# A change to a kernel

A Trainium2 kernel in Tile. Each change is traced through the code before it is run; then its result is given, and at the end why.

## The inputs

From the reference program:

~~~python
D_MODEL = 1024
BATCH = 1
SEQ = 512
DEPTH = 2
HEAD_DIM = 64
A_GROUPS = ((128, 1), (512, 4), (2048, 16))
A_HEADS_PER_GROUP = 4
A_HEADS = A_HEADS_PER_GROUP * len(A_GROUPS)
A_WIDTH = A_HEADS * HEAD_DIM
B_HEADS = D_MODEL // HEAD_DIM
B_WIDTH = B_HEADS * HEAD_DIM
N_A = DEPTH // 2
N_B = DEPTH - N_A
D_FF = 2816
CONV_W = 3
ROPE_DIM = HEAD_DIM // 4
ROPE_THETA = 500000.0
BLK = 128
EPS = 1e-6
NEG = -1e30
kernel_name = "yoco_dilated_fox_convffn_trunk"
_drawn_inputs = setup_inputs
def setup_inputs(seed: int = 0) -> dict:
    key = jax.random.key(seed)
    ks = jax.random.split(key, 14)
    def nrm(k, shape, fan_in):
        return jax.random.normal(k, shape, jnp.float32) * fan_in ** -0.5
    return {
        "x": jax.random.normal(ks[0], (BATCH, SEQ, D_MODEL), jnp.float32),
        "norm_gains": 1.0 + 0.05 * jax.random.normal(ks[1], (DEPTH, 4, D_MODEL), jnp.float32),
        "w_qkv_a": nrm(ks[2], (N_A, D_MODEL, 3 * A_WIDTH), D_MODEL),
        "w_o_a": nrm(ks[3], (N_A, A_WIDTH, D_MODEL), A_WIDTH),
        "w_q_b": nrm(ks[4], (N_B, D_MODEL, B_WIDTH), D_MODEL),
        "w_o_b": nrm(ks[5], (N_B, B_WIDTH, D_MODEL), B_WIDTH),
        "kv_norm": 1.0 + 0.05 * jax.random.normal(ks[6], (D_MODEL,), jnp.float32),
        "w_kvf": nrm(ks[7], (D_MODEL, 2 * B_WIDTH + B_HEADS), D_MODEL),
        "b_f": 3.0 + 0.5 * jax.random.normal(ks[8], (B_HEADS,), jnp.float32),
        "w_up": nrm(ks[9], (DEPTH, D_MODEL, 2 * D_FF), D_MODEL),
        "conv_w": nrm(ks[10], (DEPTH, CONV_W, 2 * D_FF), CONV_W),
        "conv_b": 0.01 * jax.random.normal(ks[11], (DEPTH, 2 * D_FF), jnp.float32),
        "w_down": nrm(ks[12], (DEPTH, D_FF, D_MODEL), D_FF),
    }
def setup_inputs(seed=0):
    import zlib
    import numpy as np
    out = dict(_drawn_inputs(seed))
    spreads = {}
    factors = {'conv_b': 4.734}
    for name, (base, spread) in spreads.items():
        noise = np.random.default_rng([zlib.crc32(name.encode()), seed]).standard_normal(out[name].shape)
        drawn = base * np.exp(spread * noise) if base else spread * noise
        out[name] = __import__('jax').numpy.asarray(drawn.astype(out[name].dtype))
    for name, factor in factors.items():
        out[name] = (out[name] * factor).astype(out[name].dtype)
    return out
~~~

## The kernel

This version passes the check below. Parts that the changes do not touch are left out, as marked.

~~~python
from contextlib import ExitStack
from itertools import chain
import concourse.bass as bass
import concourse.tile as tile
from concourse import mybir
from concourse.masks import make_identity
from concourse._compat import with_exitstack
F32 = mybir.dt.float32
F32R = mybir.dt.float32r
BF16 = mybir.dt.bfloat16
AF = mybir.ActivationFunctionType
ALU = mybir.AluOpType
D = 1024
T = 512
# ... lines 15 to 20 left out
NEG = -1e30
BIG = 3.0e38
PAIRS = range(2, 10)
ND = NF // 2
LAST = 3
class Weights:
# ... lines 27 to 33 stand in the diff
        while self.n_dma < min(n, len(self.pieces)):
            raw = self.new_raw(self.n_dma)
            for dst, src in self.pieces[self.n_dma](raw):
                self.nc.sync.dma_start(dst, src)
            self.raw[self.n_dma] = raw
            self.n_dma += 1
    def high(self, minus=False, copy=None):
# ... lines 41 to 46 stand in the diff
            else:
                for i, g in enumerate(scales):
                    s = slice(i * 1024 // len(scales), (i + 1) * 1024 // len(scales))
                    self.nc.scalar.activation(pair[:, 0, s], raw[:, s], AF.Identity, scale=g)
            self.half_done.append((raw, pair))
            if minus:
                self.minus()
    def minus(self):
        raw, pair = self.half_done[-1]
        self.nc.scalar.activation(pair[:, 1], raw, AF.Copy, scale=-1.0)
    def low(self):
        if self.half_done:
            raw, pair = self.half_done.pop()
            scales = self.scales.get(self.n_split)
            if scales is None:
                self.nc.vector.tensor_tensor(pair[:, 1], raw, pair[:, 0].bitcast(F32), ALU.subtract)
            else:
                for i, g in enumerate(scales):
                    s = slice(i * 1024 // len(scales), (i + 1) * 1024 // len(scales))
                    self.nc.vector.scalar_tensor_tensor(pair[:, 1, s], raw[:, s], g, pair[:, 0, s].bitcast(F32),
                                                        ALU.mult, ALU.subtract)
            self.ready[self.n_split] = (pair[:, 0], pair[:, 1])
            self.n_split += 1
    def take(self, k):
        self.load(self.n_split + k + self.ahead_dma)
        raws = [self.raw.pop(self.n_split + i) for i in range(k)]
        self.n_split += k
        return raws
    def low_added(self):
        if self.half_done:
            raw, pair = self.half_done.pop()
# ... lines 78 to 80 left out
    def high_added(self):
        self.high(True)
        self.low_added()
    def split(self, n):
        while self.n_split < min(n, len(self.pieces)):
            self.high()
            self.low()
    def get(self):
        self.n_get += 1
        self.split(self.n_get + self.ahead - 1)
        return self.ready.pop(self.n_get - 1)
@with_exitstack
def trunk_kernel(ctx, tc, x, norm_gains, w_qkv_a, w_o_a, w_q_b, w_o_b, kv_norm, w_kvf, b_f,
                 w_up, conv_w, conv_b, w_down, rope, out):
    nc = tc.nc
    act, dve, pool, pe, sp = nc.scalar, nc.vector, nc.gpsimd, nc.tensor, nc.sync
    cst = ctx.enter_context(tc.tile_pool(name="cst", bufs=1))
    p8 = ctx.enter_context(tc.tile_pool(name="p8", bufs=16))
# ... lines 99 to 102 left out
    def t8(shape, dt=F32, name="t8"):
        return p8.tile(shape, dt, tag="t8", name=name)
    def t4(shape, dt=F32, name="t4"):
        return p4.tile(shape, dt, tag="t4", name=name)
    def t2(shape, dt=F32, name="t2"):
        return p2.tile(shape, dt, tag="t2", name=name)
# ... lines 109 to 113 left out
    def cols(w, k0, nk, c0, nc_):
        return w[k0 * 128:(k0 + nk) * 128, c0:c0 + nc_].rearrange("(k p) c -> p k c", p=128)
    wqkv = w_qkv_a[0]
    pieces = []
    def add(f):
        pieces.append(f)
    for g in range(3):
# ... lines 121 to 126 left out
        if g == 0:
            for s in range(2):
                add(lambda raw, s=s: [(raw.rearrange("p (k c) -> p k c", k=4),
                                       cols(wqkv, 4 * s, 4, 1536, 256))])
    for s in range(4):
        add(lambda raw, s=s: [(raw.rearrange("p (k c) -> p k c", k=2), cols(wqkv, 2 * s, 2, 1792, 512))])
    def add_rows(w, chunks):
        for kc in chunks:
            add(lambda raw, kc=kc: [(raw, w[kc * 128:(kc + 1) * 128, :])])
    def add_cols(w, c):
        add(lambda raw, c=c: [(raw.rearrange("p (k c) -> p k c", k=8), cols(w, 0, 8, c, 128))])
    dT = [tc.dram_tile([ND, 128, 2048], F32, name=f"dT{l}") for l in range(2)]
    def add_ffn(l):
        for c in range(NF):
            if c // 2 not in PAIRS:
                add_cols(w_up[l], c * 128)
                add_cols(w_up[l], DFF + c * 128)
            elif c % 2 == 0:
                for c0, k0 in ((0, 0), (DFF, 0), (DFF, 4), (0, 4)):
                    add(lambda raw, c=c0 + c * 128, k0=k0: [(raw.rearrange("p (k c) -> p k c", k=4),
                                                             cols(w_up[l], k0, 4, c, 256))])
        for j in range(ND):
            add(lambda raw, j=j: [(raw[:, 0:512], w_down[l][j * 256:j * 256 + 128, 0:512]),
                                  (raw[:, 512:1024], dT[l][j, :, 0:512])])
            add(lambda raw, j=j: [(raw, dT[l][j, :, 512:1536])])
# ... lines 152 to 181 stand in the diff
    early = []
    def new_raw(n):
        if n >= 6:
            return t4([128, 1024], name="wraw")
        if n % 2 == 0:
# ... lines 187 to 192 stand in the diff
        s = slice(i * 512, (i + 1) * 512)
        for b in blocks:
            sp.dma_start(h[:, b, s], xv[b * 128:(b + 1) * 128, s])
    def load_gain(src, name):
        t = t4([128, D], name=name)
        sp.dma_start(t, bass.AP(tensor=src.tensor, offset=src.offset, ap=[[0, 128], [1, D]]))
# ... lines 199 to 204 left out
    zero = t2([128, 512], BF16, name="zero")
# ... lines 206 to 212 left out
    rt4 = t4([128, 4, 256], name="rope")
# ... lines 214 to 237 left out
    same = cst.tile([128, 4], F32, name="same")
# ... lines 239 to 247 left out
    def mm3(o, ah, al, bh, bl, first, last, shared=False):
        pe.matmul(o, ah, bh, start=first, stop=False, skip_group_check=shared)
        pe.matmul(o, ah, bl, start=False, stop=False, skip_group_check=shared)
        pe.matmul(o, al, bh, start=False, stop=last, skip_group_check=shared)
# ... lines 252 to 282 left out
    class Mix:
        def __init__(self, gain):
            self.gain, self.st = gain, {}
        def half(self, b, n, hf, o):
            self.part(b, n, o, H2[hf], n == 1)
        def part(self, b, n, o, s, last):
# ... lines 289 to 300 left out
        def add(self, b, parts=(slice(0, D),), done=None):
            _, m, sd, _ = self.st.pop(b)
            r = small(1, "rs")
            dve.reciprocal(r, sd)
            for s in parts:
                dve.scalar_tensor_tensor(h[:, b, s], m[:, s], r, h[:, b, s], ALU.mult, ALU.add)
                if done is not None:
                    done(s)
    def new_xT(name):
        hi = [t8([128, 4, T], F32R, name=f"{name}h{i}") for i in range(2)]
        lo = [t8([128, 4, T], F32R, name=f"{name}l{i}") for i in range(2)]
        return hi, lo
    def transpose_in(b, xn, xT, between=None):
# ... lines 314 to 320 left out
        for i, pt in enumerate(pts):
            if i and between is not None:
                between()
            hi, lo = xT[0][i], xT[1][i]
# ... lines 325 to 328 left out
    def feat_mm(w, xT, o, s):
        wh, wl = (t.rearrange("p (k c) -> p k c", k=8) for t in w)
        for kc in range(KD):
            bh, bl = xs(xT, kc, s)
            mm3(o[:, s], wh[:, kc, :], wl[:, kc, :], bh, bl, kc == 0, kc == KD - 1)
    ALL, LO, HI = slice(0, 512), slice(0, 256), slice(256, 512)
    class Proj:
        def __init__(self, KC, R, get_act):
            self.KC, self.R, self.get_act = KC, R, get_act
            self.w, self.banks, self.done = {}, {}, set()
        def weight(self, kc):
            while len(self.w) <= kc:
                self.w[len(self.w)] = W.get()
            return self.w[kc]
        def step(self, kc, b, hf):
            ah, al = self.get_act(kc)
            w = self.weight(kc)
            s = slice(b * 128, b * 128 + 128)
            if kc == 0:
                self.banks[b, hf] = bank([128, 512], name="acc")
            mm3(self.banks[b, hf], ah[:, s], al[:, s], w[0][:, H2[hf]], w[1][:, H2[hf]], kc == 0, kc == self.KC - 1)
# ... lines 350 to 354 left out
        def finish(self, bd, ahead, hook=None):
            n = self.KC - self.R
            if hook is None:
                for kc in range(n):
                    for b in range(NB):
                        self.both(kc, b)
                    self.w[kc] = None
# ... lines 362 to 369 stand in the diff
                for hf in range(2):
                    for i in range(self.R):
                        if b == 0 and hf == 0:
                            W.ahead = ahead + self.R - i
                        self.step(n + i, b, hf)
                    bd.half(b, hf, hf, self.banks[b, hf])
            W.ahead = 4
    class Boundary:
        order = (0, 1, 2, 3)
        narrow = False
        def __init__(self, gain_mix, gain_next, name):
            self.mix, self.gain_next, self.name = Mix(gain_mix), gain_next, name
            self.xn, self.r = {}, {}
            self.xT = None
        def half(self, i, n, hf, o):
            b = self.order[i]
            self.mix.half(b, n, hf, o)
            if n == 0:
                if i >= 2:
                    self.transpose(self.order[i - 2])
                if i >= 1:
                    self.norm(self.order[i - 1])
# ... lines 392 to 395 left out
        def norm(self, b):
            self.r[b] = (rstd_halves if b == self.order[3] else rstd_h)(b)
            self.xn[b] = normed(b, self.r[b], by_half(self.gain_next))
        def transpose(self, b):
            if self.xT is None:
                self.xT = new_xT(self.name)
            transpose_in(b, self.xn.pop(b), self.xT)
    class SharedBoundary(Boundary):
        order = (2, 3, 0, 1)
        def __init__(self, gain_mix, gains, name):
            super().__init__(gain_mix, None, name)
            self.gains = gains
        def half(self, i, n, hf, o):
            b = self.order[i]
            self.mix.half(b, n, hf, o)
            if (i, n) == (3, 0):
                self.transpose(self.order[1], lambda: self.norm(self.order[2]))
            elif n == 0 and i >= 1:
                self.norm(self.order[i - 1])
            if n == 1:
                self.mix.add(b)
            if (i, n) == (2, 1):
                self.transpose(self.order[0])
        def norm(self, b):
            self.r[b] = rstd_h(b)
            self.xn[b] = xn = t4([128, D], name="xn")
            dve.tensor_scalar(xn, h[:, b, :], self.r[b], None, ALU.mult)
        def transpose(self, b, later=None):
            if self.xT is None:
# ... lines 425 to 431 stand in the diff
                pt = bank([128, 4, 128], name="xt_ps")
                for k in range(4):
                    pe.transpose(pt[:, k, :], xn[:, (4 * i + k) * 128:(4 * i + k + 1) * 128], ident)
                xf = self.X[i][:, :, s]
                dve.tensor_tensor(xf, pt, self.gains[:, 4 * i:4 * i + 4, None].to_broadcast([128, 4, 128]), ALU.mult)
                pts.append(pt)
                xfs.append(xf)
            for i, xf in enumerate(xfs):
                hi, lo = self.xT[0][i][:, :, s], self.xT[1][i][:, :, s]
                act.copy(hi, xf)
                dve.tensor_tensor(lo, xf, hi.bitcast(F32), ALU.subtract)
            if later is not None:
                later()
            for i, pt in enumerate(pts):
# ... lines 446 to 473 stand in the diff
            act.activation(hi, n, AF.Identity, scale=g)
            dve.scalar_tensor_tensor(lo, n, g, hi.bitcast(F32), ALU.mult, ALU.subtract)
    class Final:
        order = (2, 3, 0, 1)
        narrow = True
        def __init__(self, gain_mix):
            self.mix = Mix(gain_mix)
        def out(self, b, parts=H2):
            self.mix.add(b, parts, lambda s: sp.dma_start(outv[b * 128:(b + 1) * 128, s], h[:, b, s]))
        def half(self, i, n, hf, o):
            self.mix.half(self.order[i], n, hf, o)
            if n and i < 2:
                self.out(self.order[i])
        def part(self, b, n, o, c0):
            self.mix.part(b, n, o, slice(c0, c0 + o.shape[-1]), n == 2)
            if n == 0:
                self.out(self.order[2])
            if n == 2:
                self.out(b, (slice(0, 256), slice(256, 640), slice(640, D)))
    def first_products(bd, n):
        bd.norm(3)
        outs = [bank([128, T], name="first") for _ in range(n)]
# ... lines 496 to 521 left out
    def down_sums(pairs, place, queue, lag, behind, steps=False):
        live, n = [], len(pairs)
        def store(i):
            l, j = pairs[i]
            for q, t in enumerate(live[i]):
                queue.dma_start(dT[l][j, :, q * 1024:q * 1024 + 1024], t)
        for i in range(n + lag + behind):
            if i < n:
                l, j = pairs[i]
                a, b = place()
                live.append((a, b))
                r = w_down[l][j * 256:j * 256 + 256, :].rearrange("(c p) d -> c p d", p=128)
                sp.dma_start(a, r[0])
                sp.dma_start(b[:, 0:512], r[1, :, 512:1024])
                sp.dma_start(b[:, 512:1024], r[1, :, 0:512])
            single = steps and i - lag == n - 1
            if single:
                store(i - lag - behind)
            if 0 <= i - lag < n:
                a, b = live[i - lag]
                a0, a1, b0, b1 = a[:, 0:512], a[:, 512:1024], b[:, 0:512], b[:, 512:1024]
                for o, p, m in ((a0, a1, a0), (a1, b0, a1), (b0, b0, a0), (b1, b1, b0)):
                    dve.tensor_tensor(o, p, m, ALU.subtract)
                    if single and o is not b1:
                        yield
            if i >= lag + behind and not single:
                store(i - lag - behind)
            yield
    def in_one():
        t = t8([128, 2, 1024], name="dsums")
        return t[:, 0], t[:, 1]
    def in_two():
        return [t4([128, 1024], name="dsums") for _ in range(2)]
    def ffn(l, bd, cp, nxt, ahead):
# ... lines 556 to 558 left out
        def biased(c, banks):
            bb = t4([128, 2, T], name="bb")
            for s, ch in ((0, c), (1, NF + c)):
                act.activation(bb[:, s, :], banks[s], AF.Identity, bias=cp[:, 3, ch:ch + 1],
                               scale=cp[:, 2, ch:ch + 1])
# ... lines 564 to 569 left out
        def taps(c, banks, between=None):
            bb = t4([128, 2, T], name="bb")
            for s, ch in ((0, c), (1, NF + c)):
                act.activation(bb[:, s, :], banks[s], AF.Identity, bias=cp[:, 3, ch:ch + 1],
                               scale=cp[:, 2, ch:ch + 1])
# ... lines 575 to 592 left out
        xT = None
# ... lines 594 to 614 left out
        def grab(more):
            W.load(W.n_split + 1)
            raw = W.raw.pop(W.n_split)
# ... lines 618 to 620 left out
        def prepare(p):
            first = p == PAIRS[0]
            def high(a, raw):
                w[a] = t8([128, 2, 1024], F32R, name="w")
                act.copy(w[a][:, 0], raw)
                W2[p, a] = w[a].rearrange("p s (k c) -> p s k c", k=4)
            def low(a, raw, engine=dve):
                engine.tensor_tensor(w[a][:, 1], raw, w[a][:, 0].bitcast(F32), ALU.subtract)
            def added(a, raw):
# ... lines 630 to 681 left out
        acts, one, two, raws, later2 = {}, {}, {}, {}, {}
# ... lines 683 to 728 left out
        def product_of(o, a, q, w, c, bp, first=False):
            s = slice(q * 256 + bp * 128, q * 256 + bp * 128 + 128)
            mm3(o, a[0][:, s], a[1][:, s], w[0][:, c], w[1][:, c], first, False, True)
        def mul_one(j, bp):
            wa, wb, ac = [(t[:, 0], t[:, 1]) for t in one[j]]
# ... lines 734 to 747 left out
        def p_11(j, bp, part=slice(0, 512)):
# ... lines 749 to 759 left out
        def down(nxt, ahead):
# ... lines 761 to 788 left out
            last = range(ND - LAST, ND)
# ... lines 790 to 830 left out
        def up(w, o, kcs):
            wh, wl = (t.rearrange("p (k c) -> p k c", k=8) for t in w)
# ... lines 833 to 836 left out
        first = first_products(bd, 3)
        xT = bd.xT
        first.append(bank([128, T], name="first"))
# ... lines 840 to 842 left out
        for _ in range(2):
# ... lines 844 to 848 left out
        W.ahead = 1
        steps = prepare(PAIRS[0])
        before = None
# ... lines 852 to 867 left out
        x11, x21, x22 = [(xT[0][i], xT[1][i], s) for i, s in ((0, LO), (1, LO), (1, HI))]
# ... lines 869 to 878 left out
        def keep_first(banks):
            s1 = t2([128, 2, 256], name="csum")
# ... lines 881 to 891 left out
        s1 = keep_first(banks)
        for p in PAIRS:
# ... lines 894 to 898 left out
            def sums(dst, os, src):
                for q in range(2):
                    dve.tensor_tensor(dst[q] if isinstance(dst, list) else dst[:, q], os[q], src[:, q], ALU.add)
# ... lines 902 to 943 left out
            if p + 1 in PAIRS:
                banks, s1 = later, keep_first(later)
        for _ in steps:
# ... lines 947 to 962 left out
        before = NF - 2, banks
# ... lines 964 to 974 left out
        W.ahead = 4
    st0 = sml.tile([128, 4, 8], F32, tag="st0", name="st0", bufs=1)
    st = sml.tile([128, 3, 4, 8], F32, tag="st", name="st", bufs=1)
    xT = new_xT("xa")
# ... lines 979 to 1028 left out
    def softmax(g, b, hd, s, mask, p):
        keep = st[:, g, b] if g else st0[:, b]
# ... lines 1031 to 1037 left out
    def scores(g, *blocks):
        q, todo = qkT[g], []
# ... lines 1040 to 1098 left out
        for _ in range(2):
# ... lines 1100 to 1113 left out
        fac.append(t4([128, 2, T], name="ow"))
# ... lines 1115 to 1132 left out
    OT = {}
# ... lines 1134 to 1139 left out
    def combine(g, pr):
# ... lines 1141 to 1143 left out
        hi, lo = (OT[g][:, part, pr, :] for part in range(2))
        if g:
            t = t.rearrange("p (r l) -> p r l", r=4)
            hi, lo = (a.rearrange("p (l r) -> p r l", r=4) for a in (hi, lo))
        act.copy(hi, t)
        dve.tensor_tensor(lo, t, hi.bitcast(F32), ALU.subtract)
    def v_proj0(between):
        banks = []
        ws = [[t.rearrange("p (k c) -> p k c", k=4) for t in W.get()] for _ in range(2)]
        for b in range(4):
            if b % 2 == 0:
                banks.append(bank([128, 2, 256], name="v_ps"))
            for kc in range(KD):
                wh, wl = ws[kc // 4]
# ... lines 1158 to 1169 left out
    L = later
    W.ahead = 1
# ... lines 1172 to 1206 left out
        for kc in kcs:
# ... lines 1208 to 1210 left out
    W.ready[0] = (w0[:, 0], w0[:, 1])
    W.n_split = 1
# ... lines 1213 to 1235 left out
    reorder(pool.tensor_copy, 0, 1, parts=(0,))
# ... lines 1237 to 1262 left out
    reorder(pool.tensor_copy, 0, 1, parts=(1,))
# ... lines 1264 to 1266 left out
    W.ahead = 4
    qk_post(0, 3, qk_banks[3])
    reorder(pool.tensor_copy, 2, 3, parts=(1,))
    W.split(9)
    factors_in()
    reorder(act.copy, 2, 3, parts=(0,))
    sums = down_sums([(1, 6), (1, 7)], in_two, sp, 1, 3)
    next(sums)
    def wide_proj(g, name, post, between, sums=range(4)):
        banks = [bank([128, T], name=name) for _ in range(4)]
        for s in range(4):
            w = W.get()
            wh, wl = (t.rearrange("p (k c) -> p k c", k=2) for t in w)
# ... lines 1280 to 1309 left out
    W.ahead = 3
# ... lines 1311 to 1334 left out
    grow = t2([16, 128], name="g_rows")
    sp.dma_start(grow[0:8, :], kv_norm.rearrange("(k p) -> k p", p=128))
    sp.dma_start(grow[8:16, :], norm_gains[1, 0].rearrange("(k p) -> k p", p=128))
    gcol = sml.tile([128, 16], F32, tag="gcol", name="gcol", bufs=1)
    cp = []
    def late():
        cp.append(conv_columns(rows))
        pg = bank([128, 16], name="g_ps")
# ... lines 1343 to 1348 stand in the diff
    wfp = sml.tile([128, 8, 48], F32R, tag="wfp", name="wfp", bufs=1)
    dve.memset(wfp[:, :, 16:32].bitcast(F32), 0.0)
    dve.tensor_copy(wfp[:, :, 0:16], wf)
    dve.tensor_tensor(wfp[:, :, 32:48], wf, wfp[:, :, 0:16].bitcast(F32), ALU.subtract)
    bfc = sml.tile([16, 1], F32, tag="bfc", name="bfc", bufs=1)
    sp.dma_start(bfc, b_f.rearrange("(p o) -> p o", o=1))
    bd2 = SharedBoundary(load_gain(norm_gains[0, 3], "gain03"), gcol, "xk")
    ffn(0, bd, cp[0], bd2, 4)
    kst = {}
    def keep_keys(c, o):
        if c % 2 == 0:
            kst[c // 2] = t8([128, 2, 2, T], F32R, name=f"kst{c // 2}")
        k = kst[c // 2][:, c % 2]
        act.copy(k[:, 0], o)
# ... lines 1363 to 1369 stand in the diff
        fo = bank([48, T], name="f_ps")
        for kc in range(KD):
            for part in range(2):
                pe.matmul(fo, wfp[:, kc, :], xs(bd2.xT, kc, ALL)[part], start=kc + part == 0,
                          stop=kc + part == KD)
        z = t2([16, T], name="z")
        act.activation(z, fo[0:16], AF.Identity, bias=bfc)
        dve.tensor_tensor(z, fo[32:48], z, ALU.add)
        yield
        u = t2([16, T], name="u")
        e = t2([16, T], name="e")
        dve.tensor_scalar(u, z, -1.0, None, ALU.mult)
        dve.tensor_tensor(u, u, z, ALU.min)
        act.activation(e, u, AF.Exp)
        yield
        dve.tensor_scalar(u, e, 1.0, None, ALU.add)
        dve.scalar_tensor_tensor(e, u, -1.0, e, ALU.add, ALU.subtract)
        dve.tensor_scalar(z, z, 0.0, None, ALU.min)
        lg = t2([16, T], name="lg")
        act.activation(lg, u, AF.Ln)
        dve.reciprocal(u, u)
        yield
        dve.tensor_tensor(e, e, u, ALU.mult)
        dve.tensor_tensor(lg, lg, e, ALU.subtract)
        dve.tensor_tensor(z, z, lg, ALU.subtract)
        dve.memset(u, 1.0)
        yield
# ... lines 1397 to 1430 stand in the diff
                    kc = 2 * p + k
# ... lines 1432 to 1461 stand in the diff
        if j < 8:
            bia[j, i] = t = t4([128, 2, T], name="bias")
            m = (i + 1) * 128
            s = cd[i, 2 * j:2 * j + 2, :m]
            sp.dma_start(t[:, :, :m], bass.AP(tensor=s.tensor, offset=s.offset, ap=[[0, 128], [T, 2], [1, m]]))
    qT = {}
    qps = {}
    def q_part(j, i):
        if j >= 8:
            return
        if i == 0:
            qps[j] = (bank([128, T], name="q_ps"), [t.rearrange("p (k c) -> p k c", k=8) for t in W.get()])
        o, (wh, wl) = qps[j]
        for kc in (2 * i, 2 * i + 1):
            bh, bl = xs(xTq, kc, ALL)
            mm3(o, wh[:, kc, :], wl[:, kc, :], bh, bl, kc == 0, kc == KD - 1)
    def q_high(j):
        if j >= 8:
            return
        qT[j] = t8([128, 2, T], F32R, name="qst")
        act.copy(qT[j][:, 0], qps[j][0])
    def q_low(j):
        if j >= 8:
            return
        o, t = qps.pop(j)[0], qT[j]
# ... lines 1487 to 1565 stand in the diff
        pool.affine_select(d, d, pattern=[[0, 2], [-1, 128]], compare_op=ALU.is_ge, fill=NEG, base=0,
                           channel_multiplier=1)
    sc = {}
    def f_scores(j, blocks):
        wide = blocks[0] >= 2
        if not wide:
            both = [bank([128, 2, 256], name="s_ps") for _ in range(2)]
        k = kst[j // 2][:, j % 2]
        for i in blocks:
            nn = max(256, (i + 1) * 128)
            sc[j, i] = [bank([128, T], name="s_ps") for _ in range(2)] if wide else [o[:, i] for o in both]
            for qp, kp in ((0, 0), (0, 1), (1, 0)):
                for hh in range(2):
                    own = slice(64 * hh, 64 * hh + 64)
                    pe.matmul(sc[j, i][hh][:, :nn], qT[j][own, qp, i * 128:(i + 1) * 128], k[own, kp, :nn],
                              start=qp + kp == 0, stop=qp == 1)
    def f_exp(j, i):
        n = (i + 1) * 128
        s = sc.pop((j, i))
        bias = bia.pop((j, i))
        p = t4([128, 2, T], name="prob")
# ... lines 1587 to 1601 left out
    def f_transpose(j, i):
        p, _ = prob.pop((j, i))
# ... lines 1604 to 1615 left out
    def f_pv(j, i):
# ... lines 1617 to 1619 left out
        for k in range(i + 1):
            for hh in range(2):
                hd = 2 * j + hh
                pe.matmul(o[64 * hh:64 * hh + 64, i * 128:(i + 1) * 128],
                          Vt[hd // 8][:, k, (hd % 8) * 64:(hd % 8) * 64 + 64], pT[j, i, hh][:, k, :],
                          start=k == 0, stop=k == i)
        del pT[j, i, 0], pT[j, i, 1]
    def f_out_high(j):
        o = ops[j]
        if j % 2 == 0:
            OTb[j // 2] = t8([128, 2, 2, T], F32R, name=f"OTb{j // 2}")
        t = OTb[j // 2]
        act.copy(t[:, 0, j % 2, :], o)
    def f_out_low(j):
        o, t = ops.pop(j), OTb[j // 2]
        dve.tensor_tensor(t[:, 1, j % 2, :], o, t[:, 0, j % 2, :].bitcast(F32), ALU.subtract)
    units = [(j, i) for j in range(8) for i in range(4)]
    po = Proj(8, 4, lambda kc: (OTb[kc // 2][:, 0, kc % 2, :], OTb[kc // 2][:, 1, kc % 2, :]))
    wo = W.n_get + 7
    fill = [(kc, b) for b in range(2) for kc in range(4)]
    W.ahead, W.ahead_dma = 1, 1
    for i in range(3):
        q_part(1, i)
        if i == 0:
            W.split(W.n_get + 1)
# ... lines 1645 to 1651 stand in the diff
        while pv_next < n - 2:
            j, i = units[pv_next]
            pv_next += 1
            f_pv(j, i)
            if i == 3:
                outs.append(j)
    f_scores(0, (0, 1))
    W.ahead_dma = 0
    for n in range(N + 3):
        live = n < N
        if live:
            j, i = units[n]
            load_bias(n + 3)
            if i == 2:
                q_part(j + 2, 1)
# ... lines 1667 to 1674 left out
        if live:
# ... lines 1676 to 1679 left out
            if i == 2 and j < 2 or (j, i) in ((6, 2), (7, 1)):
                W.low()
            if i == 3 and j:
                f_out_low(j - 1)
            if i != 2:
# ... lines 1685 to 1690 stand in the diff
            W.minus()
            W.low_added()
            if j == 5:
                W.high(copy=dve.tensor_copy)
                W.low()
# ... lines 1696 to 1699 left out
        while outs:
            f_out_high(outs.pop())
        if live and i == 0:
            q_high(j + 1)
        if live and (i == (j < 2) if j < 6 else (j, i) in ((6, 1), (7, 0))):
# ... lines 1705 to 1711 stand in the diff
    cp = conv_columns(load_conv(1))
    bd = Boundary(load_gain(norm_gains[1, 1], "gain11"), load_gain(norm_gains[1, 2], "gain12"), "xc")
    po.finish(bd, 4)
    ffn(1, bd, cp, Final(load_gain(norm_gains[1, 3], "gain13")), 0)
_INS = ["x", "norm_gains", "w_qkv_a", "w_o_a", "w_q_b", "w_o_b", "kv_norm", "w_kvf", "b_f",
# ... lines 1717 to 1727 left out
def kernel(**inputs):
# ... lines 1729 to 1736 left out
    for name, a in vals:
        arrays[f"in_{name}_dram"] = a
        args.append(nc.dram_tensor(f"in_{name}_dram", a.shape, _mybir.dt.from_np(a.dtype), kind="ExternalInput").ap())
    for i, (shape, dtype) in enumerate(_OUTS):
        dt = _mybir.dt.from_np(_np.dtype(dtype))
        args.append(nc.dram_tensor(f"out_{i}_dram", shape, dt, kind="ExternalOutput").ap())
# ... lines 1743 to 1746 left out
~~~

## The check

Each version is built for the chip and then run in the instruction-level simulator with its race detector on. The run must end, and the outputs must be finite and agree with the reference within bounds. A version can fail by a data race, a semaphore race, a deadlock, NaN or inf, wrong values, a read of memory that it has not written, or a refusal by the build. The simulator fills memory that was never written with NaN and refuses most reads of bytes that still belong to an earlier tile. Tile gives a tile its slot at its first write; tiles of one tag take their slots in the order in which the code first writes them, while other ready work may be reordered; a deadlock over slots is found when the kernel is built.

## Change 1, to the kernel above

~~~diff
--- before.py
+++ after.py
@@ -27,7 +27,7 @@
     def __init__(self, nc, new_raw, new_pair, pieces):
         self.nc, self.new_raw, self.new_pair, self.pieces = nc, new_raw, new_pair, pieces
         self.ahead, self.ahead_dma = 4, 2
-        self.scales = {}
+        self.scales, self.keep = {}, {}
         self.raw, self.ready, self.half_done = {}, {}, []
         self.n_dma = self.n_split = self.n_get = 0
     def load(self, n):
@@ -41,6 +41,8 @@
         if self.n_split < len(self.pieces):
             self.load(self.n_split + 1 + self.ahead_dma)
             raw, pair = self.raw.pop(self.n_split), self.new_pair()
+            if self.n_split in self.keep:
+                self.keep[self.n_split] = raw
             scales = self.scales.get(self.n_split)
             if scales is None:
                 (copy or self.nc.scalar.copy)(pair[:, 0], raw)
@@ -152,30 +154,17 @@
         add_rows(w_down[l], range(1, NF, 2))
     add_rows(w_o_a[0], range(6))
     add_ffn(0)
-    V_BLOCKS = (1024, 0), (1536, 0), (1024, 4), (1536, 4)
-    def value_block(n, p):
-        c, k = V_BLOCKS[n]
-        return cols(w_kvf, k + 2 * p, 2, c, 512)
     def two_rows(raw):
         return raw.rearrange("p (k c) -> p k c", k=2)
-    vT = tc.dram_tile([4, 2, 128, 1024], F32, name="vT")
-    def add_values(n):
+    def value_rows(r, c, p):
+        return cols(w_kvf, 4 * r + 2 * p, 2, 1024 + 512 * c, 512)
+    first_values = len(pieces)
+    for r in range(2):
         for p in range(2):
-            add(lambda raw, p=p: [(two_rows(raw), value_block(n, p))])
-    def add_value_sums(n):
-        for p in range(2):
-            add(lambda raw, p=p: [(raw, vT[n, p])])
-    add_values(0)
-    add_values(2)
+            add(lambda raw, r=r, p=p: [(two_rows(raw), value_rows(r, 0, p))])
     for c in range(8):
         add_cols(w_kvf, c * 128)
-    ADDED = set(range(len(pieces), len(pieces) + 6))
-    for n in (2, 0, 3):
-        add_value_sums(n)
-    add_cols(w_q_b[0], 0)
-    add_value_sums(1)
-    add_values(3)
-    for c in range(1, 8):
+    for c in range(8):
         add_cols(w_q_b[0], c * 128)
     add_rows(w_o_b[0], range(8))
     add_ffn(1)
@@ -187,6 +176,7 @@
             early.append(t8([128, 2, 1024], name="wearly"))
         return early[-1][:, n % 2]
     W = Weights(nc, new_raw, lambda: t8([128, 2, 1024], F32R, name="w"), pieces)
+    W.keep.update({first_values + i: None for i in range(4)})
     ctx.enter_context(tc.manual_schedule())
     h = cst.tile([128, NB, D], F32, name="h")
     def load_x(i, *blocks):
@@ -362,8 +352,8 @@
             else:
                 self.weight(n - 1)
                 for b in range(NB):
-                    if b == 2:
-                        hook()
+                    if b in hook:
+                        hook[b]()
                     for kc in range(n):
                         self.both(kc, b)
             for b in range(NB):
@@ -425,7 +415,7 @@
                 self.xT = new_xT(self.name)
                 self.X = [t8([128, 4, T], name=f"xf{i}") for i in range(2)]
                 self.nD = tc.dram_tile([NB, 2, 128, T], F32, name="nD")
-                self.n = {}
+                self.n, self.S = {}, {}
             xn, s = self.xn.pop(b), slice(b * 128, b * 128 + 128)
             pts, xfs = [], []
             for i in range(2):
@@ -446,28 +436,31 @@
                 n = t2([128, T], name="nt")
                 act.copy(n.rearrange("p (k c) -> p k c", k=4), pt)
                 pool.dma_start(self.nD[b, i], n)
-        def sums(self):
+        def parts(self, name):
             (x11, x12), (x21, x22) = [[self.X[i][:, :, s] for i in range(2)] for s in (HI, LO)]
-            self.S = [[t8([128, 4, T], F32R, name=f"{n}{i}") for n in ("xsh", "xsl")] for i in range(2)]
-            todo = []
-            for o, a, b, n, s in ((x11, x21, x11, 0, HI), (x21, x21, x22, 1, LO), (x22, x22, x11, 0, LO),
-                                  (x12, x12, x22, 1, HI)):
-                dve.tensor_tensor(o, a, b, ALU.subtract)
-                act.copy(self.S[n][0][:, :, s], o)
-                todo.append((n, s, o))
-                yield
-            for n, s, o in sorted(todo, key=lambda e: e[0]):
-                hi, lo = self.S[n]
-                dve.tensor_tensor(lo[:, :, s], o, hi[:, :, s].bitcast(F32), ALU.subtract)
-                yield
+            o, a, b = dict(T1=(x11, x21, x11), X3=(x21, x21, x22), T2=(x22, x22, x11), T4=(x12, x12, x22))[name]
+            n, s = dict(T1=(0, HI), T2=(0, LO), X3=(1, LO), T4=(1, HI))[name]
+            if n not in self.S:
+                self.S[n] = [t8([128, 4, T], F32R, name=f"{m}{n}") for m in ("xsh", "xsl")]
+            hi, lo = [t[:, :, s] for t in self.S[n]]
+            return o, a, b, hi, lo
+        def sum(self, name):
+            o, a, b, hi, _ = self.parts(name)
+            dve.tensor_tensor(o, a, b, ALU.subtract)
+            act.copy(hi, o)
+        def sum_low(self, name, added):
+            o, _, _, hi, lo = self.parts(name)
+            if added:
+                act.activation(lo, o, AF.Copy, scale=-1.0)
+                pool.dma_start(lo, o, accum_op=ALU.add)
+            else:
+                dve.tensor_tensor(lo, o, hi.bitcast(F32), ALU.subtract)
         def load_second(self, kc):
             if kc < KD:
                 self.n[kc] = n = t2([128, NB, 128], name="nt")
                 s = slice((kc % 4) * 128, (kc % 4) * 128 + 128)
                 sp.dma_start(n, self.nD[:, kc // 4, :, s].rearrange("b p t -> p b t"))
         def second(self, xT, kc):
-            if kc == 0:
-                self.load_second(0)
             self.load_second(kc + 1)
             n, g = self.n.pop(kc).rearrange("p b t -> p (b t)"), self.gains[:, 8 + kc:9 + kc]
             hi, lo = xs(xT, kc, ALL)
@@ -1343,6 +1336,9 @@
         pe.transpose(pg, grow, ident[:16, :16])
         dve.tensor_copy(gcol, pg)
     bd = Boundary(load_gain(norm_gains[0, 1], "gain01"), load_gain(norm_gains[0, 2], "gain02"), "xb")
+    down2 = down_sums([(1, 0), (1, 1)], in_one, pool, 1, 0)
+    next(down2)
+    late = {1: L(next, down2), 2: late, 3: L(next, down2)}
     Proj(6, 4, lambda kc: (OT[kc // 2][:, 0, kc % 2, :], OT[kc // 2][:, 1, kc % 2, :])).finish(bd, 4, late)
     wf = t2([128, 8, 16], name="wf")
     sp.dma_start(wf, w_kvf[:, 2048:2064].rearrange("(k p) c -> p k c", p=128))
@@ -1363,7 +1359,7 @@
         dve.tensor_tensor(k[:, 1], o, k[:, 0].bitcast(F32), ALU.subtract)
     def keys(c):
         o = bank([128, T], name="k_ps")
-        feat_mm(take(2), bd2.xT, o, ALL)
+        feat_mm(W.get(), bd2.xT, o, ALL)
         keep_keys(c, o)
     c8 = t2([16, T], name="c8")
     def gates():
@@ -1397,34 +1393,22 @@
         dve.tensor_tensor_scan(c8, u, z, 0.0, ALU.mult, ALU.add)
         dve.tensor_scalar(c8, c8, 8.0, None, ALU.mult)
         yield
-    def ahead(n):
-        while W.n_split < W.n_get + n:
-            if W.n_split in ADDED:
-                W.high_added()
+    class Split:
+        def __init__(self, raws):
+            self.raws, self.w = list(raws), [t8([128, 2, 1024], F32R, name="w") for _ in raws]
+            for w, raw in zip(self.w, raws):
+                act.copy(w[:, 0], raw)
+        def low(self, p, added=False):
+            w, raw = self.w[p], self.raws[p]
+            if added:
+                act.activation(w[:, 1], raw, AF.Copy, scale=-1.0)
+                pool.dma_start(w[:, 1], raw, accum_op=ALU.add)
             else:
-                W.high()
-                W.low()
-    def take(n):
-        w = W.get()
-        ahead(n)
-        return w
-    def value_sums():
-        for p in range(2):
-            (a, b), (c, d) = in_two(), in_two()
-            for n, t in enumerate((a, b, c, d)):
-                sp.dma_start(two_rows(t), value_block(n, p))
-            yield
-            dve.tensor_tensor(d, b, d, ALU.add)
-            dve.tensor_tensor(b, a, b, ALU.add)
-            yield
-            dve.tensor_tensor(a, a, d, ALU.add)
-            dve.tensor_tensor(c, c, a, ALU.add)
-            for n, t in ((3, d), (1, b), (0, a), (2, c)):
-                pool.dma_start(vT[n, p], t)
-            yield
+                dve.tensor_tensor(w[:, 1], raw, w[:, 0].bitcast(F32), ALU.subtract)
+            self.raws[p] = None
     def values(outs, x, tok, w, start=True):
         for p in range(2):
-            wh, wl = [two_rows(t) for t in w[p]]
+            wh, wl = [two_rows(w.w[p][:, i]) for i in range(2)]
             for i in range(2):
                 s = slice(tok + i * 128, tok + i * 128 + 128)
                 for k in range(2):
@@ -1432,30 +1416,11 @@
                     mm3(outs[i], x[0][:, kc, s], x[1][:, kc, s], wh[:, k], wl[:, k], start and kc == 0, kc == 3, True)
     def two_banks(name):
         return [bank([128, 512], name=name) for _ in range(2)]
-    down1 = down_sums([(1, j) for j in range(6)], in_two, pool, 1, 0)
-    vsums = value_sums()
-    first, second = bd2.order[:2], bd2.order[2:]
-    gate = gates()
-    W.ahead = 1
-    wv = [[W.get() for _ in range(2)] for _ in range(2)]
-    parts = [(bd2.xT[0][i], bd2.xT[1][i]) for i in range(2)]
-    v1, v11 = two_banks("v_ps"), two_banks("v_ps")
-    s1 = t4([128, 2, 512], name="s1")
-    def one_block(o, i, part):
-        s = slice(256 + i * 128, 384 + i * 128)
+    def right_values(r):
+        t = t8([128, 2, 1024], name=f"vr{r}")
         for p in range(2):
-            wh, wl = [two_rows(t) for t in wv[part][p]]
-            for k in range(2):
-                kc = 2 * p + k
-                mm3(o, parts[part][0][:, kc, s], parts[part][1][:, kc, s], wh[:, k], wl[:, k], kc == 0, kc == 3)
-    one_block(v1[0], 0, 0)
-    act.copy(s1[:, 0], v1[0])
-    W.split(W.n_split + 1)
-    one_block(v11[0], 0, 1)
-    one_block(v1[1], 1, 0)
-    bd2.transpose(second[0], lambda: bd2.norm(second[1]))
-    act.copy(s1[:, 1], v1[1])
-    one_block(v11[1], 1, 1)
+            sp.dma_start(two_rows(t[:, p]), value_rows(r, 1, p))
+        return t
     bia = {}
     def load_bias(n):
         j, i = divmod(n, 4)
@@ -1487,79 +1452,160 @@
         dve.tensor_tensor(t[:, 1], o, t[:, 0].bitcast(F32), ALU.subtract)
     cd = tc.dram_tile([4, 16, T], F32, name="cd")
     xTq = [], []
-    def query_input(kc):
-        if kc % 4 == 0:
-            for part, name in zip(xTq, ("xqh", "xql")):
-                part.append(t8([128, 4, T], F32R, name=f"{name}{kc // 4}"))
-        bd2.second(xTq, kc)
+    def query_input(*kcs):
+        for kc in kcs:
+            if kc % 4 == 0:
+                for part, name in zip(xTq, ("xqh", "xql")):
+                    part.append(t8([128, 4, T], F32R, name=f"{name}{kc // 4}"))
+            bd2.second(xTq, kc)
+    first, second = bd2.order[:2], bd2.order[2:]
+    gate = gates()
+    W.ahead = 1
+    wv = [[W.get() for _ in range(2)] for _ in range(2)]
+    left = [[W.keep.pop(first_values + 2 * r + p) for p in range(2)] for r in range(2)]
+    raw = [(bd2.xT[0][i], bd2.xT[1][i]) for i in range(2)]
+    v1, v11 = two_banks("v_ps"), two_banks("v_ps")
+    s1 = [t2([128, 512], name="s1") for _ in range(2)]
+    def one_block(o, i, part):
+        s = slice(256 + i * 128, 384 + i * 128)
+        for p in range(2):
+            wh, wl = [two_rows(t) for t in wv[part][p]]
+            for k in range(2):
+                kc = 2 * p + k
+                mm3(o, raw[part][0][:, kc, s], raw[part][1][:, kc, s], wh[:, k], wl[:, k], kc == 0, kc == 3)
+    one_block(v1[0], 0, 0)
+    right = [None, right_values(1)]
+    act.copy(s1[0], v1[0])
+    W.split(W.n_split + 1)
+    one_block(v11[0], 0, 1)
+    one_block(v1[1], 1, 0)
+    right[0] = right_values(0)
+    bd2.transpose(second[0], lambda: bd2.norm(second[1]))
+    act.copy(s1[1], v1[1])
+    W.split(W.n_split + 1)
+    one_block(v11[1], 1, 1)
+    wv = None
+    for p in range(2):
+        dve.tensor_tensor(right[1][:, p], right[0][:, p], right[1][:, p], ALU.add)
+    W.high()
     kw, kb = [W.get() for _ in range(2)], two_banks("k_ps")
-    for c in range(2):
-        feat_mm(kw[c], bd2.xT, kb[c], HI)
+    feat_mm(kw[0], bd2.xT, kb[0], HI)
     bd2.transpose(second[1])
-    next(vsums)
-    ahead(2)
-    for c in range(2):
-        feat_mm(kw[c], bd2.xT, kb[c], LO)
-        keep_keys(c, kb[c])
-        next(vsums)
-    next(vsums)
-    xsums = bd2.sums()
-    for c in range(2, 8):
-        next(xsums, None)
-        keys(c)
-        next(xsums, None)
-        if c <= 6:
-            next(gate)
-        if c <= 3:
-            next(vsums)
-        if c == 7:
-            for i in range(4):
-                rel = t2([16, T], name="rel")
-                dve.tensor_scalar(rel, c8, -1.0, c8[:, i * 128:i * 128 + 1], ALU.mult, ALU.add)
-                sp.dma_start(cd[i], rel)
-    for _ in xsums:
-        pass
-    Vt = [t8([128, 4, 512], name=f"Vt{i}") for i in range(1)]
+    feat_mm(kw[1], bd2.xT, kb[1], HI)
+    W.low()
+    wb = Split([right[1][:, p] for p in range(2)])
+    bd2.sum("T1")
+    feat_mm(kw[0], bd2.xT, kb[0], LO)
+    keep_keys(0, kb[0])
+    Vt = [t8([128, 4, 512], name="Vt0")]
     for i in range(2):
-        dve.tensor_tensor(Vt[0][:, 2 + i], v11[i], s1[:, i], ALU.add)
-    S = bd2.S
-    v3, v2, v4 = two_banks("v_ps"), two_banks("v_ps"), two_banks("v_ps")
-    values(v3, parts[1], 0, [take(2) for _ in range(2)])
-    next(down1)
-    values(v2, S[0], 0, [take(2) for _ in range(2)])
-    query_input(0)
-    r, r2 = [[t2([128, 512], name="vr") for _ in range(2)] for _ in range(2)]
+        dve.tensor_tensor(Vt[0][:, 2 + i], v11[i], s1[i], ALU.add)
+    v11 = None
+    feat_mm(kw[1], bd2.xT, kb[1], LO)
+    for p in range(2):
+        wb.low(p)
+    bd2.sum_low("T1", False)
+    keep_keys(1, kb[1])
+    kw = kb = None
+    W.high_added()
+    for p in range(2):
+        dve.tensor_tensor(right[0][:, p], left[0][p], right[0][:, p], ALU.add)
+        dve.tensor_tensor(left[0][p], left[0][p], right[1][:, p], ALU.add)
+    wa = Split(left[0])
+    wa.low(1, True)
+    keys(2)
+    bd2.sum("X3")
+    bd2.sum("T2")
+    wa.low(0)
+    bd2.sum_low("T2", False)
+    next(gate)
+    v4 = two_banks("v_ps")
+    values(v4, bd2.S[0], 256, wb)
+    wb = None
+    for p in range(2):
+        dve.tensor_tensor(left[1][p], left[1][p], left[0][p], ALU.add)
+    left[0] = None
+    right[1] = None
+    W.high_added()
+    bd2.sum("T4")
+    next(gate)
+    keys(3)
+    wc = Split(left[1])
+    left = None
+    wc.low(1, True)
+    wc.low(0)
+    bd2.sum_low("X3", True)
+    v2 = two_banks("v_ps")
+    values(v2, bd2.S[0], 0, wa)
+    wa = None
+    bd2.sum_low("T4", True)
+    next(gate)
+    r = [t2([128, 512], name="vr") for _ in range(2)]
     for i in range(2):
-        dve.tensor_tensor(r[i], v2[i], s1[:, i], ALU.subtract)
-    query_input(1)
-    next(down1)
-    values(v4, S[0], 256, [take(2) for _ in range(2)])
-    for kc in (2, 3, 4):
-        query_input(kc)
+        dve.tensor_tensor(r[i], v2[i], s1[i], ALU.subtract)
+    W.high_added()
+    keys(4)
+    next(gate)
+    wd = Split([right[0][:, p] for p in range(2)])
+    bd2.S.pop(0)
+    wd.low(0)
+    v3 = two_banks("v_ps")
+    values(v3, raw[1], 0, wc)
+    wc = None
+    last = [t4([128, 1024], name="vraw") for _ in range(2)]
+    for p in range(2):
+        sp.dma_start(two_rows(last[p]), value_rows(1, 1, p))
+    bd2.load_second(0)
+    wd.low(1)
+    right = None
     for i in range(2):
         dve.tensor_tensor(r[i], r[i], v4[i], ALU.add)
+    W.high_added()
+    next(gate)
+    keys(5)
+    for i in range(2):
         dve.tensor_tensor(Vt[0][:, i], v3[i], r[i], ALU.subtract)
+    v3 = r = None
+    values(v2, bd2.S[1], 0, wd, False)
+    wd = None
+    we = Split(last)
+    last = None
+    for p in range(2):
+        we.low(p)
+    query_input(0, 1)
+    W.high_added()
+    for i in range(4):
+        rel = t2([16, T], name="rel")
+        dve.tensor_scalar(rel, c8, -1.0, c8[:, i * 128:i * 128 + 1], ALU.mult, ALU.add)
+        sp.dma_start(cd[i], rel)
+    keys(6)
+    r = [t2([128, 512], name="vr") for _ in range(2)]
     Vt.append(t8([128, 4, 512], name="Vt1"))
-    q_part(0, 0)
+    for i in range(2):
+        dve.tensor_tensor(r[i], v2[i], s1[i], ALU.subtract)
+        dve.tensor_tensor(Vt[1][:, i], v4[i], r[i], ALU.add)
+    v4 = r = None
+    query_input(2, 3)
+    values(v2, bd2.S[1], 256, we, False)
+    we = None
+    bd2.S.pop(1)
     load_bias(0)
-    values(v2, S[1], 0, [take(2) for _ in range(2)], False)
-    q_part(0, 1)
+    query_input(4, 5)
     for i in range(2):
-        dve.tensor_tensor(r2[i], v2[i], s1[:, i], ALU.subtract)
-        dve.tensor_tensor(Vt[1][:, i], v4[i], r2[i], ALU.add)
-    for kc in (5, 6, 7):
-        query_input(kc)
+        dve.tensor_tensor(Vt[1][:, 2 + i], v2[i], s1[i], ALU.subtract)
+    v2 = s1 = None
+    query_input(6)
+    W.split(W.n_split + 1)
     load_bias(1)
-    q_part(0, 2)
-    load_bias(2)
-    q_part(0, 3)
+    keys(7)
+    query_input(7)
+    W.ahead = 2
+    for i in range(4):
+        q_part(0, i)
+        if i == 1:
+            load_bias(2)
     q_high(0)
     q_low(0)
-    values(v2, S[1], 256, [take(1) for _ in range(2)], False)
-    for i in range(2):
-        dve.tensor_tensor(Vt[1][:, 2 + i], v2[i], s1[:, i], ALU.subtract)
-    for _ in down1:
-        pass
     prob = {}
     def f_mask(j, i):
         d = bia[j, i][:, :, i * 128:(i + 1) * 128]
@@ -1645,7 +1691,8 @@
     f_mask(0, 0)
     N = len(units)
     pv_next = 0
-    down1 = down_sums([(1, 9), (1, 10)], in_one, pool, 2, 0)
+    down1 = down_sums([(1, 9), (1, 10), (1, 5)], in_one, pool, 2, 0)
+    down2 = down_sums([(1, 2), (1, 3), (1, 4)], in_one, pool, 1, 0)
     outs = []
     def values_of(n):
         nonlocal pv_next
@@ -1685,6 +1732,8 @@
                 q_part(j + 1 + (i > 0), (i + 3) % 4)
             if (j, i) in ((7, 1), (7, 2)):
                 next(down1)
+            if i == 0 and 1 <= j <= 4:
+                next(down2)
         if 2 <= n < N + 2:
             f_transpose(*units[n - 2])
         if live and i == 1 and 2 <= j < 6:
@@ -1705,7 +1754,7 @@
             W.high()
         if live and (j, i) in ((0, 1), (1, 1), (2, 1), (3, 1), (4, 1), (4, 3), (5, 2), (6, 1), (7, 0)):
             W.load(W.n_dma + 1)
-    for _ in range(2):
+    for _ in range(3):
         next(down1)
     f_out_low(7)
     W.ahead, W.ahead_dma = 4, 2
~~~

### Trace

1. Hunks in order.
- `Weights`: a `keep` dict; `high` records `raw` for listed pieces.
- Pieces: four value pieces from `first_values`, eight keys, eight `w_q_b`; `vT` and the summed pieces go.
- `finish`: `hook` becomes a dict indexed by `b`.
- `SharedBoundary`: `sums` becomes `parts`, `sum`, `sum_low`; `second` no longer loads for `kc == 0`.
- `late` becomes a dict with two steps of `down2`.
- `keys` uses `W.get()`; `Split` holds pairs of t8; `right_values` loads t8.
- The main section is reordered; `s1` becomes two t2 tiles.
- Attention loop: `down1` gains (1,5), a new `down2` covers (1,2) to (1,4).

2. Is every kept raw set before use? Pieces are added r then p, so index `first_values + 2*r + p` is row block r, part p. `wv = [[W.get() ...` forces all four through `high`, where `self.keep[self.n_split] = raw`. `left` pops afterwards, so no entry is `None`. The in-place adds on `left` follow both halves of each split, and Tile orders write after read.

3. Do the block sums agree with the removed `value_sums`? Name a=B11, b=B12, c=B21, d=B22. Old: d=b+d, b=a+b, a=a+d, c=c+a. New: `right[1]` = b+d; `right[0]` = a+b; `left[0]` = a plus the new `right[1]`; `left[1]` = c plus the new `left[0]`. `right[0]` is changed only after it was added into `right[1]`. The four agree.

4. Do the products pair up? Old: v3 with c-sum, v2 on `S[0]` at 0 with a-sum, v4 on `S[0]` at 256 with d-sum, then v2 plus `S[1]` at 0 with b-sum, then plus `S[1]` at 256 with raw B22. New: `wc`, `wa`, `wb`, `wd`, `we` in those places. `value_rows(1, 1, p)` is rows 4 on, column 1536, which is B22. The evacuations keep their signs, and `s1` is subtracted from `v2` each time. v2 is read before each `False` continuation; each half has its own bank, so the accumulation bits stay set.

5. Activation sums: `parts` gives T1 = x21-x11 into x11, X3 = x21-x22 into x21, T2 = x22-T1 into x22, T4 = x12-T2 into x12. Code order is T1, X3, T2, T4, as before, with destinations S0 HI, S1 LO, S0 LO, S1 HI. X3 reads x22 before T2 overwrites it. The low half precedes its product: T1 before v4, T2 before v2, X3 before `wd`, T4 before `we`.

6. Is `sum_low(..., True)` zero? `act.activation(lo, o, AF.Copy, scale=-1.0)` writes F32R, hence the rounded negative, and the DMA adds the full `o`, leaving the remainder. The Trainium skill's DMA page puts accumulation and casts on the GpSimd queue only; `pool.dma_start` is that queue. Its warning about other accesses beside an accumulate is met: the ACT write precedes it and the matmul follows it through tracked dependencies on those bytes. The strided source steps partitions in dim 0 only.

7. Generators. `down_sums([(1, 0), (1, 1)], ..., 1, 0)` has 3 trips; `next` runs once before `finish`, at b=1 and b=3. In the loop `down1` has 3+2=5 trips: (7,1), (7,2), then `range(3)`. `down2` has 3+1=4 trips: j=1,2,3,4 at i=0. Every store is issued, and pairs 0 to 5 are all covered. `gate` has five yields; five `next` calls precede the `rel` reads of `c8`. `L = later` is set at a printed line; its body is left out.

8. t8 slots, 16. Beginning: xT 4, X 2, wv 4, then right 2 and kw 2 make 14. After wv: 10, key2 11, wb 13, S0 hi 14; kw0 ends before kst0 (14), Vt0 15, kw1 ends (14), S0 lo 15, key3 16. After the adds `right[1]` is finished, 15.
Does `wa = Split(left[0])`, which needs 17, stick? The first tile takes slot 16. The second waits for key2, whose last reader is the matmul in `keys(2)` on PE, and that waits on nothing from `wa`. kst1 then waits for `wb`, freed by the v4 product, whose inputs were produced before `wa`. It drains.

9. Middle trip: xT 4, X 2, right0, S0 2, S1 hi, kst 2, Vt0, wa 2, key4 = 16, key4 having waited for the `keys(3)` matmul, which needs only key3. `wc` waits for `wa`, freed by the v2 product; its inputs are the T2 halves and `wa`, all issued earlier. S0 ends there too, leaving room for S1 lo. After T4 the X pair ends.
Last: xT 4, kst 4, Vt 2, xTq 4, key7 = 15, and the query weight makes 16; `keys(7)` then frees key7 and xT. No cycle appears.

10. Is release tied to the many `= None` lines? In the passing code v1, v11, kb, v3, v2, v4 stay named to the end, 12 banks against 8, so release follows the last access.

11. Banks: v1, v11, two transposes, kb reach 8 at most, and v1 ends with its copies. Later v4 2, v2 2, v3 2 and one key bank make 7.

12. t2 and t4: at the fourth gate step z, u, s1 2, r 2 and others are live, about eight. The p2 and p4 counts are in left-out lines, so no total can be formed. In the loop `down2` adds up to two t8 at j=2: kst 3, Vt 2, xTq 4, OTb 1, qT 2, weights 2, dsums 2 = 16. This is tight; a waiting load could delay SP, but the printed lines show no closed cycle.

13. `second` without its first load: `bd2.load_second(0)` precedes `query_input(0, 1)`, and each call loads kc+1. All `nD` stores come earlier, in `transpose`. `wo = W.n_get + 7` still sees q0 taken and, with `W.ahead = 2`, q1 split, as after the old `take(1)`.

14. Weighing: algebra, counts and order agree. The riskiest new access is the in-place add on kept raws, closed by `left` being popped after all four `W.get()`. The remaining doubt is slot pressure in t8, t2 and t4, which would show as a deadlock at build. The forecast is a pass.

Verdict before the run: it passes the check (chance of passing: 74 in 100).

### Result

The version deadlocked.

~~~text
DeadlockException: Deadlock detected!
Tile Vt1_6181 (needed by I-6183, InstTensorTensor from kernel.py::1586) is waiting for a slot of tag 't8' of pool 'p8' (bufs=16); all of that tag's slots are held by Vt0_5759, kst0_5756, kst1_5832, kst2_6009, kst3_6176, w_6117, w_6118, w_6135, xkh0_5447, xkh1_5448, xkl0_5449, xkl1_5450, xqh0_6123, xql0_6124, xsh1_5835, xsl1_5836.
If the tiles on a line above must be live at the same time, raise bufs= for their tag or give some of them another tag.
  line 1792, in kernel: with _tile.TileContext(nc) as tc:
~~~

## Trying a fix

The message finds all 16 `t8` slots held when `Vt1_6181` is first written: `Vt0`, four `kst`, four `xk`, `xqh0`/`xql0`, `xsh1`/`xsl1`, and three `w`. By code order `w_6117` and `w_6118` are `we`, and `w_6135` is the key-7 weight. The first write is the `i == 0` add in the rewritten loop. The `i == 1` subtraction from `v2[1]` stands behind it on the Vector queue. The product with `we` must wait for that read before it overwrites `v2[1]`, and it is the last use of `we` and S1; `keys(7)`, the last use of key 7 and the `xk` tiles, stands behind it on TensorE. So the cycle closes. Step 9's last count left out S1 and `we`. Both subtractions must precede `Vt1`; splitting the loop supplies that without moving the product.

~~~diff
--- before.py
+++ after.py
@@ -1584,4 +1584,5 @@
     for i in range(2):
         dve.tensor_tensor(r[i], v2[i], s1[i], ALU.subtract)
+    for i in range(2):
         dve.tensor_tensor(Vt[1][:, i], v4[i], r[i], ALU.add)
     v4 = r = None
~~~

With both `v2` reads done, TensorE can run the `we` product while the Vector queue waits; its end frees four `t8` slots. `Vt1` makes 13 held, `xqh1`/`xql1` 15 and the query weight 16, before `keys(7)` frees five. Two `r` tiles now live together, as the earlier pair did. The values are unchanged. The risk left is a second deadlock in the attention loop, where `down2` adds `t8` tiles close to 16. Chance of passing: 77 in 100.

The patched version passed the check.

The run confirms that splitting the loop cures the deadlock, and no second fault showed; the patched version was not run on a chip. "Both subtractions must precede `Vt1`" holds only while `Vt1` keeps its place and the `we` product adds onto `v2`; fresh banks would also lift that wait. Given up: the first add now follows the second subtraction, so `r[0]` lives longer. The printed lines show no other place to mend.

## Why change 1 failed

A wait for a slot is safe only if the last use of some holder does not depend on work queued behind the waiting write; the pool's `bufs=16` sets the limit, and here `tc.manual_schedule()` keeps the vector engine's queue in the order written. Before the change the same interleaved loop stood after all eight keys and after `v3`, so the key weights and the `bd2.xT` tiles had already ended. The change put `keys(7)` after `Vt1`.

On a chip. The build stops while the instructions are being ordered, so no program exists and nothing reaches a chip.

The trace in hindsight. Step 9 went wrong. Its "Last: xT 4, kst 4, Vt 2, xTq 4, key7 = 15" counts a moment after `we` and `bd2.S[1]` have ended, and concludes "No cycle appears". Between the middle trip and that moment it passed over the first write of `Vt1`, where the sum is 17.

It was assumed that the peak lay at the places counted. Step 8 had asked the right question of `wa`, namely who frees the next slot and what that waits for; the same question was not put to `Vt1`. Step 4 noted "v2 is read before each `False` continuation" but did not see that the second of these reads stands behind the blocked `Vt1` add. Step 14 named slot pressure in t8 as a doubt yet ranked the kept raws as the riskiest access. The patched version leaves those raws alone and passes.

To carry over. When a change reorders code around a fixed pool, count the tag's live tiles at every first write, and for each count above `bufs` find which holder can end and whether its last use waits on work queued behind that write.
